# A change to a kernel

A Trainium2 kernel in Tile. Each change is traced through the code before it is run; then its result is given, and at the end why.

## The inputs

From the reference program:

~~~python
D_MODEL = 2048
BATCH = 1
SEQ = 256
DEPTH = 2
N_EVEN = (DEPTH + 1) // 2
N_ODD = DEPTH // 2
DN_ALPHA = (2.0 * DEPTH) ** 0.25
DN_BETA = (8.0 * DEPTH) ** -0.25
LN_EPS = 1e-5
CS_BLOCK = 128
POOL_WIDTH = D_MODEL // 2
POOL_WINDOWS = (2, 4, 8, 16)
POOL_GROUPS = len(POOL_WINDOWS)
POOL_GROUP_DIM = POOL_WIDTH // POOL_GROUPS
SB_HEADS = 8
SB_HEAD_DIM = (D_MODEL - POOL_WIDTH) // SB_HEADS
SB_WIDTH = SB_HEADS * SB_HEAD_DIM
SB_BLOCK = 128
EVEN_IN = POOL_WIDTH + 3 * SB_WIDTH
EVEN_MIX = POOL_WIDTH + SB_WIDTH
SGU_WIDTH = D_MODEL
SGU_GROUPS = 8
SGU_GROUP_DIM = SGU_WIDTH // SGU_GROUPS
SGU_CHUNK = 128
ODD_IN = 2 * SGU_WIDTH
FFN_DIM = 5632
N_EXPERTS = 8
TOP_K = 2
EXPERT_DIM = 1408
kernel_name = 'hybrid_pool_stickbreak_sgu_moe_deepnorm'
_first_inputs = setup_inputs
_narrow_inputs = setup_inputs
~~~

The reference program's inputs, by name, type and shape:

~~~text
x: float32 [1, 256, 2048]
even_w_in: float32 [1, 2048, 4096]
even_pool_w: float32 [1, 4, 256, 256]
even_pool_scale: float32 [1, 1024]
even_w_out: float32 [1, 2048, 2048]
even_ln1_g: float32 [1, 2048]
even_ln1_b: float32 [1, 2048]
even_ffn_w_gu: float32 [1, 2048, 11264]
even_ffn_w_down: float32 [1, 5632, 2048]
even_ln2_g: float32 [1, 2048]
even_ln2_b: float32 [1, 2048]
odd_w_in: float32 [1, 2048, 4096]
odd_sgu_ln_g: float32 [1, 2048]
odd_sgu_ln_b: float32 [1, 2048]
odd_sgu_w: float32 [1, 8, 128, 128]
odd_sgu_b: float32 [1, 8, 128]
odd_w_out: float32 [1, 2048, 2048]
odd_ln1_g: float32 [1, 2048]
odd_ln1_b: float32 [1, 2048]
odd_router: float32 [1, 2048, 8]
odd_moe_w_gu: float32 [1, 8, 2048, 2816]
odd_moe_w_down: float32 [1, 8, 1408, 2048]
odd_ln2_g: float32 [1, 2048]
odd_ln2_b: float32 [1, 2048]
~~~

## The kernel

This version passes the check below. Parts that the changes do not touch are left out, as marked.

~~~python
import math
from contextlib import ExitStack
import numpy as np
import concourse.bass as bass
import concourse.tile as tile
from concourse import mybir
F32 = mybir.dt.float32
F32R = mybir.dt.float32r
BF16 = mybir.dt.bfloat16
I32 = mybir.dt.int32
AF = mybir.ActivationFunctionType
ALU = mybir.AluOpType
AX = mybir.AxisListType
P = 128
D = 2048
KC = D // P
NT = 2
CB = 512
NCB = D // CB
WINDOWS = (2, 4, 8, 16)
NEXP = 8
FF_BLOCKS = 5632 // CB
EXP_W = (512, 512, 384)
EXP_KC = 1408 // P
ALPHA = 4.0 ** 0.25
# ... lines 26 to 40 stand in the diff
    i = np.arange(P)
    c[:, C_IDENT:C_IDENT + P] = np.eye(P)
    c[:, C_NSUF:C_NSUF + P] = np.where(i[:, None] >= i[None, :], -1.0, 0.0)
    c[:, C_NONE:C_NONE + P] = -1.0
    c[:, C_NEG:C_NEG + P] = np.where(i[:, None] >= i[None, :], -1e30, 0.0)
    c[:, C_LT:C_LT + P] = i[:, None] < i[None, :]
    c[:, C_ONE:C_ONE + P] = 1.0
    c[:, C_IOTA1:C_IOTA1 + P] = i[None, :] + 1
    c[:, C_IOTA8:C_IOTA8 + NEXP] = np.arange(NEXP)[None, :] - NEXP
    pos = np.arange(2 * P)
    for g, w in enumerate(WINDOWS):
        cnt = np.minimum(pos + 1, w).astype(np.float32)
        s, t = pos[:, None], pos[None, :]
        m = np.where((s <= t) & (s > t - w), np.float32(1.0) / cnt[None, :], np.float32(0.0))
        m = (m - np.eye(2 * P, dtype=np.float32)).astype(np.float32)
        o = C_BAND + g * 384
# ... lines 57 to 59 left out
class Trunk:
    def __init__(self, ctx, tc, i, out):
        self.ctx, self.tc, self.nc, self.i, self.out = ctx, tc, tc.nc, i, out
    def pool(self, name, bufs=1, side=None, space=None):
        kw = {} if space is None else {"space": space}
        return self.tc.tile_pool(name=name, bufs=bufs, side=side, **kw)
    def acc(self):
        return self.pacc.tile([P, CB], F32, tag="acc", name="acc")
    def ps(self):
# ... lines 69 to 98 stand in the diff
    def transpose4(self, src, n=4):
        ps = self.ps()
        for j in range(n):
            self.nc.tensor.transpose(ps[:, j * P:(j + 1) * P], src[:, j * P:(j + 1) * P], self.ident)
        return ps
    def load_gb(self, g, b, units=False):
        res = []
        for v in (g, b):
            if units:
                ts = [self.unit("gb", F32, [P, D // 2]) for _ in range(2)]
                for k, u in enumerate(ts):
                    self.nc.sync.dma_start(u, v[k * (D // 2):(k + 1) * (D // 2)].partition_broadcast(P))
                res.append([ts[n // 2][:, (n % 2) * CB:(n % 2 + 1) * CB] for n in range(NCB)])
            else:
                r = self.praw.tile([P, D], F32, tag="raw", name="gb")
                self.nc.sync.dma_start(r, v.partition_broadcast(P))
                res.append([r[:, n * CB:(n + 1) * CB] for n in range(NCB)])
        return res
    def stats_tile(self):
        return self.psm.tile([P, NCB, 6], F32, tag="stats", name="stats", bufs=4)
    def rstd(self, stats):
        nc, s = self.nc, self.psm
        mv = s.tile([P, 2], F32, tag="mv", name="mv", bufs=4)
        nc.vector.bn_aggr(mv, stats)
        v = s.tile([P, 1], F32, tag="lnv", name="lnv", bufs=4)
        y = s.tile([P, 1], F32, tag="lny", name="lny", bufs=4)
        q = s.tile([P, 1], F32, tag="lnq", name="lnq", bufs=4)
        nc.vector.tensor_scalar(v, mv[:, 1:2], EPS, None, ALU.add)
        nc.vector.tensor_scalar(y.bitcast(I32), v.bitcast(I32), -0.5, RSQRT_MAGIC, ALU.mult, ALU.add)
        for _ in range(3):
            nc.vector.scalar_tensor_tensor(q, y, v, y, ALU.mult, ALU.mult)
# ... lines 130 to 135 stand in the diff
        v.scalar_tensor_tensor(x if out is None else out, x, rstd, B, ALU.mult, ALU.add)
    def add_stats(self, t, n, acc, stats, first):
        nc = self.nc
        hs = self.h[t][:, n * CB:(n + 1) * CB]
        if first:
            nc.vector.scalar_tensor_tensor(hs, hs, ALPHA, acc, ALU.mult, ALU.add)
        else:
# ... lines 143 to 160 stand in the diff
            xh, xl = xT[t, k // 8]
            return xh[:, k % 8, :], xl[:, k % 8, :]
        return lhs
# ... lines 164 to 196 stand in the diff
                    for t in range(NT):
                        v[t] = self.unit("v", F32, [P, 1024])
                if 2 <= n < 6:
# ... lines 200 to 207 stand in the diff
                        tok = pa.tile([P, CB], F32, tag="tok", name="tok", bufs=2)
                        nc.scalar.mul(tok, acc, 1.0 / math.sqrt(P) if n % 2 == 0 else 1.0)
                        ps = self.transpose4(tok).rearrange("p (c t) -> p c t", c=4)
                        nc.vector.tensor_copy(qk[n][:, :, t * P:(t + 1) * P], ps)
                    else:
                        p = pa.tile([P, CB], F32, tag="p", name="p", bufs=3)
                        nc.scalar.copy(p, acc)
# ... lines 215 to 219 left out
        def mlhs(k, t):
# ... lines 221 to 223 left out
    def attention(self, half, qT, kT, v):
        nc, pa = self.nc, self.pa
        if self.mixA is None:
            self.mixA = {t: (self.unit("mAh"), self.unit("mAl")) for t in range(NT)}
        W = 3 * P
        for hl in range(4):
            head = half * 4 + hl
            Z = self.ps()
            mm = nc.tensor.matmul
            mm(Z[:, 0:256], kT[:, hl, 0:P], qT[:, hl, :], start=True, stop=False, skip_group_check=True)
            mm(Z[:, 256:W], kT[:, hl, P:], qT[:, hl, P:], start=False, stop=False, skip_group_check=True)
            mm(Z[:, 0:P], self.identb, self.negm, start=False, stop=False, skip_group_check=True)
            mm(Z[:, 256:W], self.identb, self.negm, start=False, stop=False, skip_group_check=True)
            L = pa.tile([P, W], F32, tag="attL", name="attL", bufs=2)
            nc.scalar.activation(L, Z[:, :W], AF.Abs)
# ... lines 239 to 246 stand in the diff
            hs = slice(head * P, (head + 1) * P)
            mm(O[:, 0:256], v[0][:, hs], a[:, 0:256], start=True, stop=False, skip_group_check=True)
            mm(O[:, P:256], v[1][:, hs], a[:, 256:W], start=False, stop=True, skip_group_check=True)
            for t in range(NT):
                hi, lo = self.mixA[t]
                self.split_evac(O[:, t * P:(t + 1) * P], hi[:, head, :], lo[:, head, :])
    def pool_mixer(self, n, t):
        nc, pa = self.nc, self.pa
        mm = nc.tensor.matmul
        if self.mixP is None:
            self.mixP = {}
        if t not in self.mixP:
            self.mixP[t] = (self.unit("mPh"), self.unit("mPl"))
        hi, lo = self.mixP[t]
        for gl in range(2):
            g = n * 2 + gl
            bo = g * 384
            ps = self.ps()
            for c in range(2):
                cs = slice(gl * 256 + c * P, gl * 256 + (c + 1) * P)
# ... lines 267 to 269 left out
                else:
                    mm(o, self.p[0][:, cs], self.band[:, bo + P:bo + 256], start=c == 0, stop=False,
                       skip_group_check=True)
                    mm(o, self.p[1][:, cs], self.band[:, bo + 256:bo + 384], start=False, stop=True,
                       skip_group_check=True)
# ... lines 275 to 277 left out
            for d in range(2):
                for c in range(2):
                    mm(y[:, d * P:(d + 1) * P], self.poolw[:, g, c, d * P:(d + 1) * P], dT[:, c, :],
                       start=d == 0 and c == 0, stop=c == 1, skip_group_check=True)
            for d in range(2):
# ... lines 283 to 286 left out
                nc.vector.scalar_tensor_tensor(lo[:, ch, :], ys, sc, hi[:, ch, :].bitcast(F32),
                                               ALU.mult, ALU.subtract)
    def out_proj(self, w, lhs, g, b):
        stats = [self.stats_tile() for _ in range(NT)]
        for n in range(NCB):
            groups = [(*self.load_split(w[n, kg], 4, CB), 4) for kg in range(4)]
            if n == NCB - 1:
                G, B = self.load_gb(g, b)
            for t in range(NT):
# ... lines 296 to 302 stand in the diff
        with self.pool("ffn", side="right") as pf:
            def gate_up(j):
                accs = {}
                hT = {}
                for u in range(2):
                    groups = [(*self.load_split(i["even_ffn_gu"][j, u, kg], 4, CB), 4) for kg in range(4)]
                    for t in range(NT):
                        accs[u, t] = self.block(groups, lhs, t)
                        if u == 1:
                            hT[t] = self.swiglu(pf, accs[0, t], accs[1, t], CB, 4, "f")
                return hT
            def down(j, hT, last):
                groups = [(*self.load_split(i["even_ffn_down"][j, n], 4, CB), 4) for n in range(NCB)]
                order = [(t, n) for t in range(NT) for n in range(NCB)] if last else \
                        [(t, n) for n in range(NCB) for t in range(NT)]
                G = B = None
                if last:
                    G, B = self.load_gb(i["even_ln2_g"], i["even_ln2_b"])
                for t, n in order:
                    acc = self.block([groups[n]], lambda k, t: (hT[t][0][:, k, :], hT[t][1][:, k, :]), t)
                    self.add_stats(t, n, acc, stats[t] if last else None, j == 0)
                return G, B
# ... lines 325 to 330 stand in the diff
            G, B = down(FF_BLOCKS - 1, prev, True)
# ... lines 332 to 338 stand in the diff
        hi = pf.tile([P, 4, P], F32R, tag="hTh", name="hTh", bufs=4)
        lo = pf.tile([P, 4, P], F32R, tag="hTl", name="hTl", bufs=4)
# ... lines 341 to 347 stand in the diff
        with self.pool("sgu", side="right") as pg:
            wT = pg.tile([P, 8, P], F32, tag="sguw", name="sguw", bufs=1)
            bB = pg.tile([P, 8, P], F32, tag="sgub", name="sgub", bufs=1)
            v = {(t, hf): pg.tile([P, 1024], F32, tag="sguv", name="sguv", bufs=4)
                 for t in range(NT) for hf in range(2)}
            mT = {}
            stats = [self.stats_tile() for _ in range(NT)]
            G = B = None
            for n in range(8):
                groups = [(*self.load_split(i["odd_w_in"][n, kg], 4, CB), 4) for kg in range(4)]
                if n == 1:
                    nc.sync.dma_start(wT, i["odd_sgu_w"].rearrange("p (g t) -> p g t", g=8))
# ... lines 360 to 365 stand in the diff
                    acc = self.block(groups, lhs, t)
                    if n < 4:
                        vs = v[t, n // 2][:, (n % 2) * CB:(n % 2 + 1) * CB]
                        nc.scalar.activation(vs, acc, AF.Gelu_apprx_tanh)
                        nc.vector.bn_stats(stats[t][:, n, :], vs)
                        if n == 3:
                            mean, rstd = self.rstd(stats[t])
                            for q in range(4):
                                vs = v[t, q // 2][:, (q % 2) * CB:(q % 2 + 1) * CB]
                                self.ln_apply(vs, mean, rstd, G[q], B[q])
                                ps = self.ps()
                                for j in range(4):
                                    c = q * 4 + j
                                    nc.tensor.matmul(ps[:, j * P:(j + 1) * P],
                                                     v[t, q // 2][:, (c % 8) * P:(c % 8 + 1) * P],
                                                     wT[:, c // 2, :], start=True, stop=True)
                                if q % 2 == 0:
                                    mT[t, q // 2] = self.unit("mT", F32)
                                nc.vector.tensor_tensor(
                                    mT[t, q // 2][:, (q % 2) * 4:(q % 2) * 4 + 4, :].rearrange(
                                        "p (g c) t -> p g c t", c=2),
                                    ps.rearrange("p (g c t) -> p g c t", g=2, c=2),
                                    bB[:, q * 2:q * 2 + 2, :].unsqueeze(2).to_broadcast([P, 2, 2, P]),
                                    ALU.add)
                    else:
                        q = n - 4
# ... lines 392 to 398 stand in the diff
                            mix[t, q // 2] = (self.unit("mxh"), self.unit("mxl"))
                        hi, lo = mix[t, q // 2]
                        self.split_evac(m, hi[:, cs, :], lo[:, cs, :])
        return self.lhs_of(mix)
    def moe(self, stats, G, B):
        nc, tc, i = self.nc, self.tc, self.i
        with self.pool("moe", side="right") as pm:
            self.pm = pm
            router = pm.tile([P, KC, NEXP], F32, tag="router", name="router", bufs=1)
            nc.sync.dma_start(router, i["odd_router"].rearrange("p (k e) -> p k e", k=KC))
# ... lines 409 to 438 stand in the diff
                if t == 1:
                    mm(pp[:, :NEXP], self.c[:, C_ONE:C_ONE + P], sel[0], start=False, stop=True)
                pos1[t] = pm.tile([P, NEXP], F32, tag="pos1", name="pos1", bufs=2)
                nc.vector.scalar_tensor_tensor(pos1[t], pp[:, :NEXP], 1.0, sel[t], ALU.add, ALU.mult)
            cnt = self.ps()
            mm(cnt[:, :NEXP], self.c[:, C_ONE:C_ONE + P], sel[0], start=True, stop=False)
            mm(cnt[:, :NEXP], self.c[:, C_ONE:C_ONE + P], sel[1], start=False, stop=True)
# ... lines 446 to 492 stand in the diff
        def small(tag, w=NEXP):
            return s.tile([P, w], F32, tag=tag, name=tag, bufs=2)
        logits = small("logits")
        vec.tensor_copy(logits, lg[:, :NEXP])
        m8 = small("m8")
        vec.max(m8, logits)
        eq = small("eq")
        i8 = self.c[:, C_IOTA8:C_IOTA8 + NEXP]
        idx = small("idx", 1)
        ohs = []
        for r in range(2):
            if r == 0:
                vec.tensor_scalar(eq, logits, m8[:, 0:1], None, ALU.is_equal)
# ... lines 506 to 510 left out
            vec.tensor_scalar(oh, i8, idx, None, ALU.is_equal)
            ohs.append(oh)
# ... lines 513 to 515 left out
        vec.tensor_tensor(ex, m8[:, 1:2], m8[:, 0:1], ALU.subtract)
        nc.scalar.activation(ex, ex, AF.Exp)
        vec.tensor_scalar(w1, ex, 1.0, None, ALU.add)
        vec.reciprocal(w1, w1)
        vec.tensor_tensor(w2, ex, w1, ALU.mult)
        sel = small("sel")
        gates = small("gates")
        vec.tensor_tensor(sel, ohs[0], ohs[1], ALU.add)
# ... lines 524 to 570 stand in the diff
            for u in range(2):
                groups = []
                for kg in range(4):
                    if b < 2:
                        src = i["odd_moe_gu"][e, b * 2 + u, kg]
                    else:
                        src = i["odd_moe_gu2"][e, u, kg]
                    groups.append((*self.load_split(src, 4, w), 4))
# ... lines 579 to 587 stand in the diff
            groups = []
            for kg, kc in enumerate((4, 4, 3)):
                src = i["odd_moe_down"][e, n][:, kg * 4 * CB:kg * 4 * CB + kc * CB]
# ... lines 591 to 597 stand in the diff
                ps = self.ps()
# ... lines 599 to 620 stand in the diff
        for t in range(NT):
            nc.sync.dma_start(self.h[t], i["x"][t * P:(t + 1) * P, :])
# ... lines 623 to 634 stand in the diff
    with ExitStack() as ctx:
        Trunk(ctx, tc, i, out).build()
def pack_cols(w, cols, kgroups, width):
    kc = w.shape[0] // (P * kgroups)
    v = np.stack([w[:, c:c + width] for c in cols])
    v = v.reshape(len(cols), kgroups, kc, P, width)
    return np.ascontiguousarray(v.transpose(0, 1, 3, 2, 4)).reshape(len(cols), kgroups, P, kc * width)
def layouts(x, even_w_in, even_pool_w, even_pool_scale, even_w_out, even_ln1_g, even_ln1_b,
            even_ffn_w_gu, even_ffn_w_down, even_ln2_g, even_ln2_b,
            odd_w_in, odd_sgu_ln_g, odd_sgu_ln_b, odd_sgu_w, odd_sgu_b, odd_w_out,
            odd_ln1_g, odd_ln1_b, odd_router, odd_moe_w_gu, odd_moe_w_down,
            odd_ln2_g, odd_ln2_b):
    a = {}
    x2 = np.ascontiguousarray(x[0])
# ... lines 649 to 653 left out
    a["even_w_in"] = pack_cols(even_w_in[0], cols, 4, CB)
    a["even_pool_w"] = np.ascontiguousarray(
        even_pool_w[0].reshape(4, 2, P, 256).transpose(2, 0, 1, 3)).reshape(P, 4 * 2 * 256)
    a["even_pool_scale"] = np.ascontiguousarray(even_pool_scale[0].reshape(8, P).T)
    wo = pack_cols(even_w_out[0], range(0, D, CB), 4, CB)
    a["even_w_out"] = np.ascontiguousarray(wo[:, [2, 3, 0, 1]])
    for n, v in (("even_ln1_g", even_ln1_g), ("even_ln1_b", even_ln1_b), ("even_ln2_g", even_ln2_g),
                 ("even_ln2_b", even_ln2_b), ("odd_ln1_g", odd_ln1_g), ("odd_ln1_b", odd_ln1_b),
                 ("odd_ln2_g", odd_ln2_g), ("odd_ln2_b", odd_ln2_b),
                 ("odd_sgu_ln_g", odd_sgu_ln_g), ("odd_sgu_ln_b", odd_sgu_ln_b)):
        a[n] = np.ascontiguousarray(v[0])
    ff = FF_BLOCKS * CB
    cols = [c for j in range(FF_BLOCKS) for c in (j * CB, ff + j * CB)]
    a["even_ffn_gu"] = pack_cols(even_ffn_w_gu[0], cols, 4, CB).reshape(FF_BLOCKS, 2, 4, P, 4 * CB)
# ... lines 668 to 673 stand in the diff
    a["odd_router"] = np.ascontiguousarray(
        odd_router[0].reshape(KC, P, NEXP).transpose(1, 0, 2)).reshape(P, KC * NEXP)
    ed = EXP_KC * P
    gu = odd_moe_w_gu[0]
    a["odd_moe_gu"] = np.stack([pack_cols(gu[x], [0, ed, CB, ed + CB], 4, CB) for x in range(NEXP)])
    a["odd_moe_gu2"] = np.stack([pack_cols(gu[x], [2 * CB, ed + 2 * CB], 4, EXP_W[2]) for x in range(NEXP)])
    wd = odd_moe_w_down[0].reshape(NEXP, EXP_KC, P, NCB, CB)
    a["odd_moe_down"] = np.ascontiguousarray(wd.transpose(0, 3, 2, 1, 4)).reshape(NEXP, NCB, P, EXP_KC * CB)
    return a
def build_nc(shapes):
# ... lines 684 to 686 left out
    out = nc.dram_tensor("out_0_dram", (NT * P, D), F32, kind="ExternalOutput").ap()
# ... lines 688 to 696 left out
~~~

## The check

Each version is built for the chip and then run in the instruction-level simulator with its race detector on. The run must end, and the outputs must be finite and agree with the reference within bounds. A version can fail by a data race, a semaphore race, a deadlock, NaN or inf, wrong values, a read of memory that it has not written, or a refusal by the build. The simulator fills memory that was never written with NaN and refuses most reads of bytes that still belong to an earlier tile. Tile gives a tile its slot at its first write; tiles of one tag take their slots in the order in which the code first writes them, while other ready work may be reordered; a deadlock over slots is found when the kernel is built.

## Change 1, to the kernel above

~~~diff
--- before.py
+++ after.py
@@ -26,15 +26,15 @@
 EPS = 1e-5
 RSQRT_MAGIC = float(0x5F3759DF)
 C_IDENT = 0
-C_NSUF = 128
-C_NONE = 256
-C_NEG = 384
-C_LT = 512
-C_ONE = 640
-C_IOTA1 = 768
-C_IOTA8 = 896
-C_MAIN = 904
-C_BAND = C_MAIN
+C_LT = 128
+C_ONE = 256
+C_IOTA1 = 384
+C_IOTA8 = 512
+C_MAIN = 520
+C_NSUF = C_MAIN
+C_NONE = C_NSUF + 128
+C_NEG = C_NONE + 128
+C_BAND = C_NEG + 128
 C_ALL = C_BAND + 4 * 384
 def make_consts():
     c = np.zeros((P, C_ALL), np.float32)
@@ -69,30 +69,38 @@
         return self.pps.tile([P, CB], F32, tag="ps", name="ps")
     def unit(self, name, dt=F32R, shape=None):
         return self.punit.tile(shape or [P, 8, P], dt, tag="unit", name=name)
-    def load_split(self, src, kc, w):
+    def load_split(self, src, kc, w, parts=1):
         nc = self.nc
         raw = self.praw.tile([P, kc, w], F32, tag="raw", name="raw")
-        nc.sync.dma_start(raw, src.rearrange("p (k n) -> p k n", k=kc))
         wh = self.pw.tile([P, kc, w], F32R, tag="wh", name="wh")
         wl = self.pw.tile([P, kc, w], F32R, tag="wl", name="wl")
-        nc.scalar.copy(wh, raw)
-        nc.vector.tensor_tensor(wl, raw, wh.bitcast(F32), ALU.subtract)
+        src = src.rearrange("p (k n) -> p k n", k=kc)
+        step = kc // parts
+        for q in range(0, kc, step):
+            qs = slice(q, q + step)
+            nc.sync.dma_start(raw[:, qs, :], src[:, qs, :])
+            nc.scalar.copy(wh[:, qs, :], raw[:, qs, :])
+            nc.vector.tensor_tensor(wl[:, qs, :], raw[:, qs, :], wh[:, qs, :].bitcast(F32), ALU.subtract)
         return wh, wl
     def mm3(self, acc, xh, xl, wh, wl, first, last):
         mm = self.nc.tensor.matmul
         mm(acc, xh, wh, start=first, stop=False)
         mm(acc, xh, wl, start=False, stop=False)
         mm(acc, xl, wh, start=False, stop=last)
+    def blocks(self, groups, lhs, tiles, w=CB):
+        accs = {t: self.acc() for t in tiles}
+        n = sum(g[2] for g in groups)
+        k0 = 0
+        for wh, wl, kc in groups:
+            for t in tiles:
+                for j in range(kc):
+                    k = k0 + j
+                    xh, xl = lhs(k, t)
+                    self.mm3(accs[t][:, :w], xh, xl, wh[:, j, :], wl[:, j, :], k == 0, k == n - 1)
+            k0 += kc
+        return accs
     def block(self, groups, lhs, t, w=CB):
-        acc = self.acc()
-        n = sum(g[2] for g in groups)
-        k = 0
-        for wh, wl, kc in groups:
-            for j in range(kc):
-                xh, xl = lhs(k, t)
-                self.mm3(acc[:, :w], xh, xl, wh[:, j, :], wl[:, j, :], k == 0, k == n - 1)
-                k += 1
-        return acc
+        return self.blocks(groups, lhs, [t], w)[t]
     def split_evac(self, src, hi, lo):
         self.nc.scalar.copy(hi, src)
         self.nc.vector.tensor_tensor(lo, src, hi.bitcast(F32), ALU.subtract)
@@ -130,6 +138,10 @@
             nc.vector.tensor_scalar(q, q, -0.5, 1.5, ALU.mult, ALU.add)
             nc.vector.tensor_tensor(y, y, q, ALU.mult)
         return mv[:, 0:1], y
+    def nmr(self, mean, rstd):
+        r = self.psm.tile([P, 1], F32, tag="nmr", name="nmr", bufs=4)
+        self.nc.vector.scalar_tensor_tensor(r, mean, -1.0, rstd, ALU.mult, ALU.mult)
+        return r
     def ln_apply(self, x, mean, rstd, G, B, out=None):
         v = self.nc.vector
         v.scalar_tensor_tensor(x, x, mean, G, ALU.subtract, ALU.mult)
@@ -143,18 +155,32 @@
             nc.vector.tensor_tensor(hs, hs, acc, ALU.add)
         if stats is not None:
             nc.vector.bn_stats(stats[:, n, :], hs)
-    def ln_to_lhs(self, t, stats, G, B, xT):
+    def ln_to_lhs(self, t, stats, which, xT):
+        nc = self.nc
         mean, rstd = self.rstd(stats)
+        gc, bc = self.lncols[:, 2 * which, :], self.lncols[:, 2 * which + 1, :]
         for half in range(2):
             xh = self.unit("xh")
             xl = self.unit("xl")
             for q in range(2):
                 n = half * 2 + q
                 hs = self.h[t][:, n * CB:(n + 1) * CB]
-                self.ln_apply(hs, mean, rstd, G[n], B[n])
+                nc.vector.tensor_scalar(hs, hs, mean, rstd, ALU.subtract, ALU.mult)
                 ps = self.transpose4(hs).rearrange("p (c t) -> p c t", c=4)
-                self.split_evac(ps, xh[:, q * 4:q * 4 + 4, :], xl[:, q * 4:q * 4 + 4, :])
+                f = self.pln.tile([P, 4, P], F32, tag="lnT", name="lnT")
+                for j in range(4):
+                    c = n * 4 + j
+                    nc.scalar.activation(f[:, j, :], ps[:, j, :], AF.Identity, bias=bc[:, c:c + 1],
+                                         scale=gc[:, c:c + 1])
+                self.split_evac(f, xh[:, q * 4:q * 4 + 4, :], xl[:, q * 4:q * 4 + 4, :])
             xT[t, half] = (xh, xl)
+    def finish_h(self, G, B):
+        v = self.nc.vector
+        for t in range(NT):
+            for n in range(NCB):
+                hs = self.h[t][:, n * CB:(n + 1) * CB]
+                v.tensor_tensor(hs, hs, G[n], ALU.mult)
+                v.tensor_tensor(hs, hs, B[n], ALU.add)
     @staticmethod
     def lhs_of(xT):
         def lhs(k, t):
@@ -164,33 +190,44 @@
     def even_mixer(self):
         nc, i = self.nc, self.i
         xT = {}
-        for t in range(NT):
-            for half in range(2):
-                xh, xl = self.unit("x0h"), self.unit("x0l")
-                raw = self.praw.tile([P, 8, P], F32, tag="raw", name="xraw")
-                nc.sync.dma_start(raw, i["xT"][t, half].rearrange("p (k n) -> p k n", k=8))
-                self.split_evac(raw, xh, xl)
-                xT[t, half] = (xh, xl)
+        first = []
+        def load_x(t, half):
+            xh, xl = self.unit("x0h"), self.unit("x0l")
+            raw = self.praw.tile([P, 8, P], F32, tag="raw", name="xraw")
+            nc.sync.dma_start(raw, i["xT"][t, half].rearrange("p (k n) -> p k n", k=8))
+            for q in range(2):
+                qs = slice(q * 4, q * 4 + 4)
+                self.split_evac(raw[:, qs, :], xh[:, qs, :], xl[:, qs, :])
+            xT[t, half] = (xh, xl)
+        for kg in range(4):
+            if kg % 2 == 0:
+                load_x(0, kg // 2)
+            first.append((*self.load_split(i["even_w_in"][0, kg], 4, CB, parts=2 if kg == 0 else 1), 4))
+            if kg % 2 == 0:
+                load_x(1, kg // 2)
+        self.load_consts()
         lhs = self.lhs_of(xT)
         with self.pool("att", side="right") as pa:
             self.pa = pa
-            self.band = pa.tile([P, 4 * 384], F32, tag="band", name="band", bufs=1)
+            self.ca = pa.tile([P, C_ALL - C_MAIN], F32, tag="ca", name="ca", bufs=1)
+            self.band = self.ca[:, C_BAND - C_MAIN:]
+            self.nsuf = self.ca[:, 0:P]
+            self.none = self.ca[:, P:2 * P]
             self.poolw = pa.tile([P, 4, 2, 256], F32, tag="poolw", name="poolw", bufs=1)
             self.pscale = pa.tile([P, 8], F32, tag="pscale", name="pscale", bufs=1)
             self.negm = pa.tile([P, P], BF16, tag="negm", name="negm", bufs=1)
             self.identb = pa.tile([P, P], BF16, tag="identb", name="identb", bufs=1)
-            nc.vector.tensor_copy(self.negm, self.c[:, C_NEG:C_NEG + P])
-            nc.vector.tensor_copy(self.identb, self.ident)
             self.mixA = None
             self.mixP = None
             v = {}
             qk = {}
             for n in range(8):
-                groups = []
-                for kg in range(4):
-                    groups.append((*self.load_split(i["even_w_in"][n, kg], 4, CB), 4))
+                groups = first if n == 0 else [
+                    (*self.load_split(i["even_w_in"][n, kg], 4, CB), 4) for kg in range(4)]
                 if n == 2:
-                    nc.sync.dma_start(self.band, i["consts"][:, C_BAND:C_ALL])
+                    nc.sync.dma_start(self.ca, i["consts"][:, C_MAIN:C_ALL])
+                    nc.vector.tensor_copy(self.negm, self.ca[:, 2 * P:3 * P])
+                    nc.vector.tensor_copy(self.identb, self.ident)
                     nc.sync.dma_start(self.poolw, i["even_pool_w"].rearrange("p (g c d) -> p g c d", g=4, c=2))
                     nc.sync.dma_start(self.pscale, i["even_pool_scale"])
                 if n == 0:
@@ -200,8 +237,9 @@
                     qk[n] = self.unit("qkT", F32, [P, 4, 2 * P])
                 if n == 6:
                     self.p = {}
+                both = self.blocks(groups, lhs, range(NT)) if n == 0 else None
                 for t in range(NT):
-                    acc = self.block(groups, lhs, t)
+                    acc = both[t] if n == 0 else self.block(groups, lhs, t)
                     if n < 2:
                         nc.scalar.copy(v[t][:, n * CB:(n + 1) * CB], acc)
                     elif n < 6:
@@ -239,8 +277,8 @@
             nc.scalar.activation(L, L, AF.Exp, scale=-1.0)
             nc.scalar.activation(L, L, AF.Ln, bias=1.0)
             nc.vector.scalar_tensor_tensor(L, Z[:, :W], 0.0, L, ALU.max, ALU.add)
-            mm(Z[:, :W], self.c[:, C_NSUF:C_NSUF + P], L, start=False, stop=False, skip_group_check=True)
-            mm(Z[:, P:256], self.c[:, C_NONE:C_NONE + P], L[:, 256:W], start=False, stop=True, skip_group_check=True)
+            mm(Z[:, :W], self.nsuf, L, start=False, stop=False, skip_group_check=True)
+            mm(Z[:, P:256], self.none, L[:, 256:W], start=False, stop=True, skip_group_check=True)
             a = pa.tile([P, W], F32, tag="atta", name="atta", bufs=2)
             nc.scalar.activation(a, Z[:, :W], AF.Exp)
             O = self.ps()
@@ -296,7 +334,7 @@
                 acc = self.block(groups, lhs, t)
                 self.add_stats(t, n, acc, stats[t], True)
         return stats, G, B
-    def ffn(self, xT):
+    def ffn(self, xT, G, B):
         nc, i = self.nc, self.i
         lhs = self.lhs_of(xT)
         stats = [self.stats_tile() for _ in range(NT)]
@@ -325,6 +363,8 @@
             prev = None
             for j in range(FF_BLOCKS):
                 hT = gate_up(j)
+                if j == 0:
+                    self.finish_h(G, B)
                 if prev is not None:
                     down(j - 1, prev, False)
                 prev = hT
@@ -332,7 +372,7 @@
         return stats, G, B
     def swiglu(self, pf, gate, up, w, nch, tag):
         nc = self.nc
-        s = pf.tile([P, CB], F32, tag="silu", name="silu", bufs=2)
+        s = self.pln.tile([P, CB], F32, tag="lnT", name="silu")
         nc.scalar.activation(s[:, :w], gate[:, :w], AF.Silu)
         nc.vector.tensor_tensor(s[:, :w], s[:, :w], up[:, :w], ALU.mult)
         ps = self.transpose4(s, nch)
@@ -341,7 +381,7 @@
         pv = ps[:, :w].rearrange("p (c t) -> p c t", c=nch)
         self.split_evac(pv, hi[:, :nch, :], lo[:, :nch, :])
         return hi, lo
-    def sgu(self, xT):
+    def sgu(self, xT, G0, B0):
         nc, i = self.nc, self.i
         lhs = self.lhs_of(xT)
         mix = {}
@@ -360,6 +400,8 @@
                     nc.sync.dma_start(bB.rearrange("p g t -> p (g t)"), i["odd_sgu_b"].partition_broadcast(P))
                     nc.gpsimd.affine_select(wT, wT, pattern=[[0, 8], [1, P]], compare_op=ALU.is_ge, fill=0.0,
                                             base=0, channel_multiplier=-1)
+                if n == 1:
+                    self.finish_h(G0, B0)
                 if n == 3:
                     G, B = self.load_gb(i["odd_sgu_ln_g"], i["odd_sgu_ln_b"])
                 for t in range(NT):
@@ -392,7 +434,7 @@
                         u = pg.tile([P, CB], F32, tag="sguu", name="sguu", bufs=2)
                         nc.scalar.activation(u, acc, AF.Gelu_apprx_tanh)
                         ps = self.transpose4(u).rearrange("p (c t) -> p c t", c=4)
-                        m = pg.tile([P, 4, P], F32, tag="sgum", name="sgum", bufs=2)
+                        m = self.pln.tile([P, 4, P], F32, tag="lnT", name="sgum")
                         cs = slice((q % 2) * 4, (q % 2) * 4 + 4)
                         nc.vector.tensor_tensor(m, ps, mT[t, q // 2][:, cs, :], ALU.mult)
                         if q % 2 == 0:
@@ -409,30 +451,39 @@
             xtok = {}
             sel, pos1, gg = {}, {}, {}
             for t in range(NT):
+                gg[t] = pm.tile([P, 2 * P], F32R, tag="gg", name="gg", bufs=2)
+                nc.vector.tensor_copy(gg[t][:, :P], self.ident)
+                nc.gpsimd.memset(gg[t][:, P:].bitcast(F32), 0.0)
+            for t in range(NT):
                 mean, rstd = self.rstd(stats[t])
+                nmr = self.nmr(mean, rstd) if t else None
                 lg = self.acc()
                 for half in range(2):
                     xtok[t, half] = (self.unit("xth", shape=[P, 1024]), self.unit("xtl", shape=[P, 1024]))
                 for n in range(NCB):
                     hs = self.h[t][:, n * CB:(n + 1) * CB]
-                    self.ln_apply(hs, mean, rstd, G[n], B[n])
+                    if t:
+                        nc.scalar.activation(hs, hs, AF.Identity, bias=nmr, scale=rstd)
+                        nc.vector.tensor_tensor(hs, hs, G[n], ALU.mult)
+                        nc.vector.tensor_tensor(hs, hs, B[n], ALU.add)
+                    else:
+                        self.ln_apply(hs, mean, rstd, G[n], B[n])
                     ps = self.transpose4(hs)
-                    rT = pm.tile([P, CB], F32, tag="silu", name="rT", bufs=2)
+                    rT = self.pln.tile([P, CB], F32, tag="lnT", name="rT")
                     nc.scalar.copy(rT, ps)
                     for j in range(4):
                         k = n * 4 + j
                         nc.tensor.matmul(lg[:, :NEXP], rT[:, j * P:(j + 1) * P], router[:, k, :],
                                          start=k == 0, stop=k == KC - 1)
-                for n in range(NCB):
-                    hs = self.h[t][:, n * CB:(n + 1) * CB]
                     xh, xl = xtok[t, n // 2]
                     cs = slice((n % 2) * CB, (n % 2 + 1) * CB)
-                    self.split_evac(hs, xh[:, cs], xl[:, cs])
+                    nc.scalar.copy(xh[:, cs], hs)
+                    eng = nc.gpsimd if t and n < 3 else nc.vector
+                    eng.tensor_tensor(xl[:, cs], hs, xh[:, cs].bitcast(F32), ALU.subtract)
                 sel[t], gates = self.top2(lg)
-                gt = pm.tile([P, NEXP, 2], F32R, tag="gg", name="gg", bufs=2)
-                nc.scalar.copy(gt[:, :, 0], gates)
-                nc.vector.tensor_tensor(gt[:, :, 1], gates, gt[:, :, 0].bitcast(F32), ALU.subtract)
-                gg[t] = gt
+                gv = gg[t][:, P:P + 2 * NEXP].rearrange("p (e s) -> p e s", s=2)
+                nc.scalar.copy(gv[:, :, 0], gates)
+                nc.vector.tensor_tensor(gv[:, :, 1], gates, gv[:, :, 0].bitcast(F32), ALU.subtract)
                 pp = self.ps()
                 mm = nc.tensor.matmul
                 mm(pp[:, :NEXP], self.c[:, C_LT:C_LT + P], sel[t], start=True, stop=t == 0)
@@ -446,47 +497,49 @@
             most = pm.tile([P, 1], I32, tag="most", name="most", bufs=1)
             nc.vector.tensor_reduce(most, cnt[:, :NEXP], AX.X, ALU.max)
             fstats = [self.stats_tile() for _ in range(NT)]
-            gat = None
+            gat = self.gather(xtok, [pos1[t][:, 0:2] for t in range(NT)], gg, 0, 0)
             for e in range(NEXP):
-                if gat is None:
-                    gat = self.gather(xtok, [pos1[t][:, e:e + 1] for t in range(NT)],
-                                      [gg[t][:, e, :] for t in range(NT)], 0)
-                hT = self.expert_up(e, gat)
-                nxt = None
-                if e + 1 < NEXP:
-                    nxt = self.gather(xtok, [pos1[t][:, e + 1:e + 2] for t in range(NT)],
-                                      [gg[t][:, e + 1, :] for t in range(NT)], 0)
+                cur = gat
+                hT = self.expert_up(e, cur, e % 2)
+                if e % 2 and e + 1 < NEXP:
+                    gat = self.gather(xtok, [pos1[t][:, e + 1:e + 3] for t in range(NT)], gg, e + 1, 0)
                 if e == NEXP - 1:
                     G, B = self.load_gb(i["odd_ln2_g"], i["odd_ln2_b"], units=True)
-                self.expert_down(e, gat, hT, e == 0, fstats if e == NEXP - 1 else None)
-                gat = nxt
+                self.expert_down(e, cur, e % 2, hT, e == 0, fstats if e == NEXP - 1 else None)
             most_v = nc.values_load(most[0:1, 0:1], min_val=0, max_val=2 * P)
             with tc.If(most_v > P):
                 pr = pm.tile([P, NT, NEXP], F32, tag="pr", name="pr", bufs=1)
-                gr = pm.tile([P, NT, NEXP, 2], F32R, tag="gr", name="gr", bufs=1)
                 for t in range(NT):
                     nc.vector.tensor_copy(pr[:, t, :], pos1[t])
-                    nc.vector.tensor_copy(gr[:, t, :, :], gg[t].bitcast(F32))
-                with tc.For_i(0, NEXP, 1) as e:
-                    gat = self.gather(xtok, [pr[:, t, 0:1] for t in range(NT)],
-                                      [gr[:, t, 0, :] for t in range(NT)], P)
-                    hT = self.expert_up(e, gat)
-                    self.expert_down(e, gat, hT, False, None)
-                    pr2 = pm.tile([P, NT, NEXP], F32, tag="pr2", name="pr2", bufs=1)
-                    gr2 = pm.tile([P, NT, NEXP, 2], F32, tag="gr2", name="gr2", bufs=1)
-                    nc.vector.tensor_copy(pr2, pr)
-                    nc.vector.tensor_copy(gr2, gr.bitcast(F32))
-                    nc.vector.tensor_copy(pr[:, :, 0:NEXP - 1], pr2[:, :, 1:NEXP])
-                    nc.vector.tensor_copy(gr[:, :, 0:NEXP - 1, :], gr2[:, :, 1:NEXP, :])
+                with tc.For_i(0, NEXP, 2) as e:
+                    gat = self.gather(xtok, [pr[:, t, 0:2] for t in range(NT)], gg, 0, P)
+                    for p in range(2):
+                        hT = self.expert_up(e + p, gat, p)
+                        self.expert_down(e + p, gat, p, hT, False, None)
+                    sh = pm.tile([P, NT, 3 * NEXP], F32, tag="sh", name="sh", bufs=1)
+                    for t in range(NT):
+                        gv = gg[t][:, P:P + 2 * NEXP]
+                        nc.vector.tensor_copy(sh[:, t, :NEXP], pr[:, t, :])
+                        nc.vector.tensor_copy(sh[:, t, NEXP:], gv.bitcast(F32))
+                        nc.vector.tensor_copy(pr[:, t, 0:NEXP - 2], sh[:, t, 2:NEXP])
+                        nc.vector.tensor_copy(gv[:, 0:2 * NEXP - 4], sh[:, t, NEXP + 4:3 * NEXP])
                 for t in range(NT):
                     for n in range(NCB):
                         nc.vector.bn_stats(fstats[t][:, n, :], self.h[t][:, n * CB:(n + 1) * CB])
+            k = 0
             for t in range(NT):
                 mean, rstd = self.rstd(fstats[t])
+                nmr = self.nmr(mean, rstd)
                 for n in range(NCB):
                     hs = self.h[t][:, n * CB:(n + 1) * CB]
-                    self.ln_apply(hs, mean, rstd, G[n], B[n])
+                    if k % 3 == 2:
+                        self.ln_apply(hs, mean, rstd, G[n], B[n])
+                    else:
+                        nc.scalar.activation(hs, hs, AF.Identity, bias=nmr, scale=rstd)
+                        nc.vector.tensor_tensor(hs, hs, G[n], ALU.mult)
+                        nc.gpsimd.tensor_tensor(hs, hs, B[n], ALU.add)
                     nc.sync.dma_start(self.out[t * P:(t + 1) * P, n * CB:(n + 1) * CB], hs)
+                    k += 1
     def top2(self, lg):
         nc, s = self.nc, self.pm
         vec = nc.vector
@@ -524,47 +577,54 @@
         vec.tensor_scalar(gates, ohs[0], w1, None, ALU.mult)
         vec.scalar_tensor_tensor(gates, ohs[1], w2, gates, ALU.mult, ALU.add)
         return sel, gates
-    def gather(self, xtok, pos, gates, offset):
+    def gather(self, xtok, pos, gg, e, offset):
         nc, pm = self.nc, self.pm
         mm = nc.tensor.matmul
         Dt = []
         for t in range(NT):
-            d = pm.tile([P, P], F32R, tag="Dt", name="Dt", bufs=4)
-            if offset:
-                nc.vector.tensor_scalar(d, self.iota1, float(offset), pos[t], ALU.add, ALU.is_equal)
-            else:
-                nc.vector.tensor_scalar(d, self.iota1, pos[t], None, ALU.is_equal)
+            d = pm.tile([P, 2, P], F32R, tag="Dt", name="Dt", bufs=2)
+            for p in range(2):
+                if offset:
+                    nc.vector.tensor_scalar(d[:, p, :], self.iota1, float(offset), pos[t][:, p:p + 1],
+                                            ALU.add, ALU.is_equal)
+                else:
+                    nc.vector.tensor_scalar(d[:, p, :], self.iota1, pos[t][:, p:p + 1], None, ALU.is_equal)
             Dt.append(d)
-        ps = self.ps()
-        mm(ps[:, 0:P], Dt[0], self.identr, start=True, stop=True, skip_group_check=True)
-        mm(ps[:, P:256], Dt[1], self.identr, start=False, stop=True, skip_group_check=True)
-        for t in range(NT):
-            mm(ps[:, 256:258], Dt[t], gates[t], start=False, stop=t == 1, skip_group_check=True)
-        DT = pm.tile([P, NT, P], F32R, tag="DT", name="DT", bufs=2)
-        nc.scalar.copy(DT, ps[:, 0:256].rearrange("p (a b) -> p a b", a=2))
-        gs2 = pm.tile([P, 2], F32, tag="gs2", name="gs2", bufs=2)
-        gs = pm.tile([P, 1], F32, tag="gs", name="gs", bufs=2)
-        nc.vector.tensor_copy(gs2, ps[:, 256:258])
-        nc.vector.tensor_tensor(gs, gs2[:, 0:1], gs2[:, 1:2], ALU.add)
         xe = {}
-        for half in range(2):
+        for q in range(4):
             for part in range(2):
-                u = self.unit("xe")
-                for q in range(2):
+                u = self.unit("xe", shape=[P, 4, 2 * P])
+                for r in range(2):
                     ps = self.ps()
-                    for j in range(4):
-                        o = ps[:, j * P:(j + 1) * P]
-                        cs = slice((q * 4 + j) * P, (q * 4 + j + 1) * P)
+                    for j in range(2):
+                        o = ps[:, j * 256:(j + 1) * 256]
+                        c = q * 4 + r * 2 + j
+                        cs = slice((c % 8) * P, (c % 8 + 1) * P)
                         for t in range(NT):
-                            mm(o, xtok[t, half][part][:, cs], Dt[t], start=t == 0, stop=t == 1)
-                    nc.scalar.copy(u[:, q * 4:q * 4 + 4, :], ps.rearrange("p (c t) -> p c t", c=4))
-                xe[half, part] = u
-        return xe, DT, gs
-    def expert_up(self, e, gat):
+                            mm(o, xtok[t, c // 8][part][:, cs], Dt[t].rearrange("p a b -> p (a b)"),
+                               start=j == 0 and t == 0, stop=t == 1, skip_group_check=True)
+                    nc.scalar.copy(u[:, r * 2:r * 2 + 2, :], ps.rearrange("p (c t) -> p c t", c=2))
+                xe[q, part] = u
+        DTs, gss = [], []
+        for p in range(2):
+            ps = self.ps()
+            for t in range(NT):
+                mm(ps[:, t * 256:(t + 1) * 256], Dt[t][:, p, :], gg[t], start=t == 0, stop=True,
+                   skip_group_check=True)
+            DT = pm.tile([P, NT, P], F32R, tag="DT", name="DT", bufs=3)
+            pv = ps.rearrange("p (a b) -> p a b", a=2)
+            nc.scalar.copy(DT, pv[:, :, 0:P])
+            gs = pm.tile([P, 1], F32, tag="gs", name="gs", bufs=4)
+            nc.vector.tensor_reduce(gs, pv[:, :, P + 2 * (e + p):P + 2 * (e + p) + 2], AX.XY, ALU.add)
+            DTs.append(DT)
+            gss.append(gs)
+        return xe, DTs, gss
+    def expert_up(self, e, gat, p):
         i, pm = self.i, self.pm
         xe = gat[0]
         def lhs(k, t):
-            return xe[k // 8, 0][:, k % 8, :], xe[k // 8, 1][:, k % 8, :]
+            ts = slice(p * P, (p + 1) * P)
+            return xe[k // 4, 0][:, k % 4, ts], xe[k // 4, 1][:, k % 4, ts]
         hT = []
         for b, w in enumerate(EXP_W):
             accs = []
@@ -579,9 +639,9 @@
                 accs.append(self.block(groups, lhs, 0, w))
             hT.append(self.swiglu(pm, accs[0], accs[1], w, w // P, "m"))
         return hT
-    def expert_down(self, e, gat, hT, first, stats):
+    def expert_down(self, e, gat, p, hT, first, stats):
         nc, i, pm = self.nc, self.i, self.pm
-        _, DT, gs = gat
+        DT, gs = gat[1][p], gat[2][p]
         def lhs(k, t):
             return hT[k // 4][0][:, k % 4, :], hT[k // 4][1][:, k % 4, :]
         for n in range(NCB):
@@ -591,7 +651,7 @@
                 groups.append((*self.load_split(src, kc, CB), kc))
             acc = self.block(groups, lhs, 0)
             yh = pm.tile([P, CB], F32R, tag="yh", name="yh", bufs=2)
-            yl = pm.tile([P, CB], F32R, tag="yl", name="yl", bufs=2)
+            yl = pm.tile([P, CB], F32R, tag="yl", name="yl", bufs=1)
             nc.scalar.mul(yh, acc, gs)
             nc.vector.scalar_tensor_tensor(yl, acc, gs, yh.bitcast(F32), ALU.mult, ALU.subtract)
             for t in range(NT):
@@ -599,22 +659,26 @@
                 nc.tensor.matmul(ps, DT[:, t, :], yh, start=True, stop=False)
                 nc.tensor.matmul(ps, DT[:, t, :], yl, start=False, stop=True)
                 self.add_stats(t, n, ps, None if stats is None else stats[t], first)
+    def load_consts(self):
+        nc, i = self.nc, self.i
+        nc.sync.dma_start(self.c, i["consts"][:, 0:C_MAIN])
+        nc.sync.dma_start(self.lncols, i["ln_cols"].rearrange("p (a c) -> p a c", a=4))
     def build(self):
         nc, ctx, i = self.nc, self.ctx, self.i
         e = ctx.enter_context
         pc = e(self.pool("const"))
         self.psm = e(self.pool("small"))
+        self.pln = e(self.pool("ln", 2))
         self.praw = e(self.pool("raw", 4))
         self.pw = e(self.pool("w", 4))
         self.punit = e(self.pool("units", 18))
         self.pacc = e(self.pool("acc", 4, space=bass.MemoryType.PSUM))
         self.pps = e(self.pool("ps", 4, space=bass.MemoryType.PSUM))
         self.c = pc.tile([P, C_MAIN], F32, tag="c", name="c")
-        self.identr = pc.tile([P, P], F32R, tag="identr", name="identr")
-        nc.sync.dma_start(self.c, i["consts"][:, 0:C_MAIN])
+        self.lncols = pc.tile([P, 4, KC], F32, tag="lncols", name="lncols")
         self.ident = self.c[:, C_IDENT:C_IDENT + P]
         self.iota1 = self.c[:, C_IOTA1:C_IOTA1 + P]
-        nc.vector.tensor_copy(self.identr, self.ident)
+        nc.scalar.preload_act_table_set("natural_log_exp_and_others")
         mlhs = self.even_mixer()
         ph = e(self.pool("h", side="right"))
         self.h = [ph.tile([P, D], F32, tag=f"h{t}", name=f"h{t}") for t in range(NT)]
@@ -623,12 +687,12 @@
         stats, G, B = self.out_proj(i["even_w_out"], mlhs, i["even_ln1_g"], i["even_ln1_b"])
         xT = {}
         for t in range(NT):
-            self.ln_to_lhs(t, stats[t], G, B, xT)
-        stats, G, B = self.ffn(xT)
+            self.ln_to_lhs(t, stats[t], 0, xT)
+        stats, G, B = self.ffn(xT, G, B)
         xT = {}
         for t in range(NT):
-            self.ln_to_lhs(t, stats[t], G, B, xT)
-        mlhs = self.sgu(xT)
+            self.ln_to_lhs(t, stats[t], 1, xT)
+        mlhs = self.sgu(xT, G, B)
         stats, G, B = self.out_proj(i["odd_w_out"], mlhs, i["odd_ln1_g"], i["odd_ln1_b"])
         self.moe(stats, G, B)
 def trunk_kernel(tc, i, out):
@@ -668,6 +732,8 @@
     wd = even_ffn_w_down[0].reshape(FF_BLOCKS, 4, P, NCB, CB)
     a["even_ffn_down"] = np.ascontiguousarray(wd.transpose(0, 3, 2, 1, 4)).reshape(FF_BLOCKS, NCB, P, 4 * CB)
     a["odd_w_in"] = pack_cols(odd_w_in[0], [2048, 2560, 3072, 3584, 0, 512, 1024, 1536], 4, CB)
+    a["ln_cols"] = np.ascontiguousarray(np.stack(
+        [v[0].reshape(KC, P).T for v in (even_ln1_g, even_ln1_b, even_ln2_g, even_ln2_b)], axis=1)).reshape(P, 4 * KC)
     a["odd_sgu_w"] = np.ascontiguousarray(odd_sgu_w[0].transpose(2, 0, 1)).reshape(P, 8 * P)
     a["odd_sgu_b"] = np.ascontiguousarray(odd_sgu_b[0].reshape(8 * P))
     a["odd_w_out"] = pack_cols(odd_w_out[0], range(0, D, CB), 4, CB)
~~~

### Trace

1. The hunks in diff order:
- Constants: the attention columns move behind C_MAIN = 520.
- `load_split` gains `parts`, and `blocks` shares one weight load among tiles (tag "acc").
- `nmr` is new in `psm`. `ln_to_lhs` uses `lncols` and tag "lnT". `finish_h` is new.
- `even_mixer` preloads x and weight groups, then constants. `ca` replaces `band`.
- Attention reads `self.nsuf` and `self.none`.
- `ffn` and `sgu` take G and B, and scratch in `swiglu` and `sgu` moves to "lnT".
- `moe` gets a wide `gg`, Identity activations, gathers for pairs of experts, and an overflow loop with step 2.
- `gather` makes xe as eight units of [P, 4, 256]. DT has 3 buffers, Dt 2, gs 4.
- `expert_up` and `expert_down` take `p`. `yl` has 1 buffer.
- `build` drops identr and adds `pln`, `lncols` and a table preload. `layouts` adds ln_cols.

2. Constants. C_IOTA8 = 512, plus 8 gives 520. The second part holds nsuf 0:128, none 128:256, neg 256:384, then the band. `self.ca[:, C_BAND - C_MAIN:]` starts at 384 and C_ALL - C_MAIN = 1920. `negm` copies 2P:3P after the DMA at n == 2, and attention comes after q and k blocks begin at n = 2. The names agree with their bytes.

3. Does the preload have enough slots? Four x tiles and four weight groups pass through four raw slots, each freed by its two evacuations. `first` holds four wh and four wl, exactly the 4 buffers, and block n = 0 consumes them. With parts=2 and kc = 4, step is 2: trips q = 0 and q = 2 cover the tile. In `blocks`, k runs 0..15 for each t, with start at k == 0 and stop at k == 15, in two separate acc banks. This closes.

4. LN columns. `v[0].reshape(KC, P).T` puts feature c*128+p at [p, c]; stacking on axis 1 gives [P, 4, 16] in order g1, b1, g2, b2. `ln_to_lhs` uses 2*which and c = n*4+j, so after the transpose each feature sits on its partition and scale and bias are per-partition operands. The Trainium skill gives ACTIVATE as func(scale * in + bias), with [128,1] pointer operands allowed. The values agree with the old formula.

5. Is h left without G and B where something reads it? In `ffn`, `finish_h` is issued after gate_up(0); the first add_stats on h is in down(0), issued at j = 1. In `sgu` it is issued at n == 1, and h is next read in the odd out_proj. Both precede the reader.

6. G and B now hold two raw slots across later load_splits. Two slots stay free for gate_up(0), each returned after its copy and subtract. `finish_h` opens no tile and needs only h and G/B, so it cannot be stuck behind a slot. This closes.

7. New operands in `moe`. `gg` is 256 columns: ident in 0:128, zero after it, gates in 128:144. Both gpsimd operations act on SBUF. The DT matmul for p writes ps[:, t*256:(t+1)*256] with start only at t == 0, filling one 512-column bank; t = 1 lands on cleared bits and overwrites. The gs slice is P + 2*(e+p), width 2, over both t: e = 0, p = 0 gives 128:130, and e = 6, p = 1 gives 142:144. The main indexing holds. The gg memset goes through an F32 bitcast into an F32R tile; no printed line shows a check on that.

8. Main gather. j = 0 writes 0:256 and j = 1 writes 256:512, with start only at j == 0 and t == 0. For c = 0..15, xtok[t, c // 8] and c % 8 are in range, and `expert_up` reads xe[k // 4] at k % 4. Expert 0 reads columns 0:128, expert 1 reads 128:256. These match.

9. SBUF space in the moe phase, in bytes against the old version. Outside: c falls 1536, identr falls 512, lncols adds 256, nmr adds about 128, ln adds 4096, net +2432. Inside: silu -4096, gg about +1920, DT +1024, yl -2048, gs2/gr/pr2/gr2 and sh nearly cancel. The net is a slight decrease. Space is not the problem.

10. Unit slots: `self.pool("units", 18)` with one tag "unit". How many are live in the main expert loop? xtok takes 2 tiles × 2 halves × 2 parts = 8. xe takes 4 q × 2 parts = 8, so 16. The next gather is issued at odd e after expert_up, the last reader of the current xe, so the old eight can be freed before the new eight are complete. At e = 7 no gather follows; xe frees, and `load_gb(..., units=True)` takes 2 vectors × 2 halves = 4. Live: 8 + 4 = 12. The main path closes.

11. What is live in `tc.If(most_v > P)`? The body is built whatever the data.
- xtok's eight are read by `self.gather(xtok, ... P)` inside For_i, so none is free.
- The four gb tiles were first written by DMA before the If, and the final loop after it reads `G[n]` and `B[n]`, so none is free.
- The gather opens `u = self.unit("xe", shape=[P, 4, 2 * P])` eight times. expert_up for p = 0 and p = 1 reads all eight, since k // 4 covers 0..3 for hi and lo.

Demand is 8 + 4 + 8 = 20 against 18.

12. Trip by hand: xe[0,0] through xe[2,1] take the last six slots. The first write of xe[3,0] needs a seventh. The six cannot be released before expert_up(e+1) reads them for its last weight block, which is issued after the gather; each block also needs xe[3,0] and xe[3,1] for k = 12..15 before its accumulation ends. gb waits for the code after the If, and xtok for the gather itself. The wait is a cycle. The old overflow gather made 4 xe, so 8 + 4 + 4 = 16 fitted.

13. Could gb take slots later than xe? Tiles of one tag are first written in code order, and load_gb stands before the If, so no. All of these are 4096-byte units of one tag, so no smaller slot helps.

14. Weighing. The slot cycle in the overflow body is certain, independent of schedule and router counts, and is met when the kernel is built. The gg bitcast write is only an open possibility. The forecast is a deadlock over the "unit" slots.

Verdict before the run: it deadlocks (chance of passing: 5 in 100).

### Result

The version deadlocked.

~~~text
DeadlockException: Deadlock detected!
Tile xe_15140 (needed by I-15118, BassTileConditionalBlock from kernel.py::510) is waiting for a slot of tag 'unit' of pool 'units' (bufs=18); only 12 of that tag's slots are held (by gb_14832, gb_14833, gb_14836, gb_14837, xth_8531, xth_8533, xth_8649, xth_8651, xtl_8532, xtl_8534, xtl_8650, xtl_8652), but this control-flow block can't start until as many are free as its body uses.
If the tiles on a line above must be live at the same time, raise bufs= for their tag or give some of them another tag.
  line 760, in kernel: nc = build_nc({n: v.shape for n, v in a.items()})
  line 754, in build_nc: with tile.TileContext(nc) as tc:
~~~

## Trying a fix

Step 11 found it: the 12 "unit" slots held are four gb and eight xt tiles, leaving 6 of bufs=18 for the body's eight xe tiles. The message sharpens step 12: the block itself cannot start. Loading gb after the block frees four slots, without more SBUF.

~~~diff
--- before.py
+++ after.py
@@ -504,6 +504,4 @@
                 if e % 2 and e + 1 < NEXP:
                     gat = self.gather(xtok, [pos1[t][:, e + 1:e + 3] for t in range(NT)], gg, e + 1, 0)
-                if e == NEXP - 1:
-                    G, B = self.load_gb(i["odd_ln2_g"], i["odd_ln2_b"], units=True)
                 self.expert_down(e, cur, e % 2, hT, e == 0, fstats if e == NEXP - 1 else None)
             most_v = nc.values_load(most[0:1, 0:1], min_val=0, max_val=2 * P)
@@ -527,4 +525,5 @@
                     for n in range(NCB):
                         nc.vector.bn_stats(fstats[t][:, n, :], self.h[t][:, n * CB:(n + 1) * CB])
+            G, B = self.load_gb(i["odd_ln2_g"], i["odd_ln2_b"], units=True)
             k = 0
             for t in range(NT):
~~~

At the block, eight xtok tiles leave ten slots for eight xe tiles. The gb tiles are first written after them, and only the final loop reads G and B, so both demands fit. Tile sizes and pool totals stay as they were. The remaining risk is a fault behind the build error: the memset into F32R gg through a bitcast, or the expression e + p as an expert index. Neither is shown to fail, so a pass is likelier. Chance of passing: 80 in 100.

The patched version passed the check.

The run confirms that the block can be scheduled with the `gb` tiles first written after it, and that the check accepts the `gg` memset and `e + p` as written; it does not show that the inputs enter the block, and the patched version was not run on a chip. The patch cures the slot cycle. It gives up the overlap of the G and B loads with the last `expert_down`. Two slots of tag "raw", taken after the block, could hold G and B instead.

## Why change 1 failed

The rule that decides it comes from the message: a control-flow block cannot start until as many slots are free as its body uses, not counting those that its tiles already hold (here the eight of `xtok`). Here tiles whose readers stand inside the block, or after it on the `h` that its body rewrites, cannot give theirs up first. Before the change the overflow `gather` opened four `xe`, one per half and part, and 8 + 4 + 4 = 16 fitted in 18.

On a chip. The build stops while the instructions are being ordered, so no program exists and nothing reaches a chip.

The trace in hindsight. The forecast was right, and step 11 decided it.

Step 12 is false where it says "xe[0,0] through xe[2,1] take the last six slots" and that the first write of `xe[3,0]` waits. The message names no `xe` tile among the holders: the whole conditional block waits at its start. Step 14 repeats the error where it places the slot cycle "in the overflow body".

Step 2 rested on left-out lines for where `attention` is called. Step 3 says that each raw slot is freed by two evacuations; the x tiles and the group loaded with `parts=2` are each read by four instructions, which does not change its conclusion. Step 7 says "Both gpsimd operations", but the changed lines of `moe` have three: the `gg` memset, the `xl` subtraction and the final add of `B[n]`; all three act on SBUF. Step 7 left the memset through `bitcast(F32)` open; the patched version keeps it and passes, so the check accepts it. The patched version also keeps the changes that steps 3 to 6 and 8 closed.

To carry over. When a change enlarges what a helper allocates, recount the tag at every call, including the one inside a conditional block. Add the slots that tiles first written in the block's body use to those of tiles first written before it and held for readers inside it, or for readers after it that depend on its body, and compare that with `bufs` even if the runtime condition is rarely met.
